# A change to a kernel

A Trainium2 kernel in Tile. Each change is traced through the code before it is run; then its result is given, and at the end why.

## The inputs

From the reference program:

~~~python
D_MODEL = 1024
BATCH = 1
SEQ = 256
DEPTH = 1
SSM_WIDTH = D_MODEL // 2
SSM_GROUP = 16
SSM_GROUPS = SSM_WIDTH // SSM_GROUP
SSM_STATE = 64
DT_MIN = 1e-3
DT_MAX = 1e-1
ATTN_HEADS = 8
HEAD_DIM = 64
ATTN_WIDTH = ATTN_HEADS * HEAD_DIM
MOBA_BLOCK = 256
MOBA_TOPK = 3
Q_CHUNK = 16
D_FF = 4 * D_MODEL
RMS_EPS = 1e-6
NEG_INF = -1e30
IN_COLS = SSM_WIDTH + 3 * ATTN_WIDTH + 2 * D_MODEL
kernel_name = "hybrid_s5_moba_gated_block"
_drawn_inputs = setup_inputs
def setup_inputs(seed: int = 0) -> dict:
    key = jax.random.key(seed)
    ks = jax.random.split(key, 24)
    f32 = jnp.float32
    def nrm(k, shape, scale):
        return jax.random.normal(k, shape, f32) * scale
    def gain(k):
        return 1.0 + 0.01 * jax.random.normal(k, (DEPTH, D_MODEL), f32)
    x = jax.random.normal(ks[0], (BATCH, SEQ, D_MODEL), f32)
    lam_re = -0.5 + 0.01 * jax.random.normal(ks[1], (DEPTH, SSM_GROUPS, SSM_STATE), f32)
    lam_im = (math.pi * jnp.arange(SSM_STATE, dtype=f32))[None, None, :] \
        + 0.01 * jax.random.normal(ks[2], (DEPTH, SSM_GROUPS, SSM_STATE), f32)
    log_dt = jax.random.uniform(ks[3], (DEPTH, SSM_GROUPS), f32,
                                minval=math.log(DT_MIN), maxval=math.log(DT_MAX))
    return {
        "x": x,
        "g_pre_mix": gain(ks[4]),
        "w_in": nrm(ks[5], (DEPTH, D_MODEL, IN_COLS), D_MODEL ** -0.5),
        "lam_re": lam_re,
        "lam_im": lam_im,
        "log_dt": log_dt,
        "b_re": nrm(ks[6], (DEPTH, SSM_GROUPS, SSM_STATE, SSM_GROUP), (2 * SSM_GROUP) ** -0.5),
        "b_im": nrm(ks[7], (DEPTH, SSM_GROUPS, SSM_STATE, SSM_GROUP), (2 * SSM_GROUP) ** -0.5),
        "c_re": nrm(ks[8], (DEPTH, SSM_GROUPS, SSM_GROUP, SSM_STATE), (2 * SSM_STATE) ** -0.5),
        "c_im": nrm(ks[9], (DEPTH, SSM_GROUPS, SSM_GROUP, SSM_STATE), (2 * SSM_STATE) ** -0.5),
        "d_skip": nrm(ks[10], (DEPTH, SSM_WIDTH), 1.0),
        "w_glu": nrm(ks[11], (DEPTH, SSM_WIDTH, SSM_WIDTH), SSM_WIDTH ** -0.5),
        "b_glu": nrm(ks[12], (DEPTH, SSM_WIDTH), 0.01),
        "w_branch_a": nrm(ks[13], (DEPTH, SSM_WIDTH, D_MODEL), SSM_WIDTH ** -0.5),
        "w_branch_b": nrm(ks[14], (DEPTH, ATTN_WIDTH, D_MODEL), ATTN_WIDTH ** -0.5),
        "w_out": nrm(ks[15], (DEPTH, D_MODEL, D_MODEL), D_MODEL ** -0.5),
        "g_post_mix": gain(ks[16]),
        "g_pre_ffn": gain(ks[17]),
        "w_ff1": nrm(ks[18], (DEPTH, D_MODEL, D_FF), D_MODEL ** -0.5),
        "w_ff2": nrm(ks[19], (DEPTH, D_FF, D_MODEL), D_FF ** -0.5),
        "g_post_ffn": gain(ks[20]),
    }
def setup_inputs(seed=0):
    import zlib
    import numpy as np
    out = dict(_drawn_inputs(seed))
    spreads = {}
    factors = {'g_pre_mix': 5.971,
     'lam_re': 200.0,
     'b_glu': 62.422,
     'g_post_mix': 200.0,
     'g_pre_ffn': 200.0,
     'g_post_ffn': 200.0,
     'lam_im': 35.56,
     'log_dt': 40.056,
     'b_re': 50.28,
     'b_im': 50.416,
     'c_re': 50.008,
     'c_im': 49.168}
    for name, (base, spread) in spreads.items():
        noise = np.random.default_rng([zlib.crc32(name.encode()), seed]).standard_normal(out[name].shape)
        drawn = base * np.exp(spread * noise) if base else spread * noise
        out[name] = __import__('jax').numpy.asarray(drawn.astype(out[name].dtype))
    for name, factor in factors.items():
        out[name] = (out[name] * factor).astype(out[name].dtype)
    return out
~~~

## The kernel

This version passes the check below.

~~~python
from contextlib import ExitStack
import numpy as np
import concourse.bass as bass
import concourse.tile as tile
from concourse import mybir
from concourse._compat import with_exitstack
F32 = mybir.dt.float32
F32R = mybir.dt.float32r
I32 = mybir.dt.int32
AF = mybir.ActivationFunctionType
ALU = mybir.AluOpType
AX = mybir.AxisListType
PSUM = bass.MemoryType.PSUM
P = 128
T = 256
D = 1024
KT = D // P
NI = 16
L = 4
NB = T // L
EPS = 1e-6
NEG = -1e30
MAGIC = 12582912.0
TWO_PI = 6.283185307179586
C1 = 6.28125
C2 = 0.0019350051879882812
C3 = 3.019916e-07
C23 = TWO_PI - C1
PI_IN = 3.1415925
NOSYNC = mybir.DependencyInfo(mybir.DependencyClass.NoSync, mybir.DependencyReason.DATA)
HALVES = ((slice(0, 64), slice(0, 16)), (slice(64, 128), slice(16, 32)))
def bcast(t, n):
    return t.unsqueeze(2).to_broadcast([P, t.shape[1], n])
def interleave(*gens):
    gens = list(gens)
    while gens:
        for g in list(gens):
            if next(g, "end") == "end":
                gens.remove(g)
def pair_b(t):
    return t.unsqueeze(1).to_broadcast([P, 2, T])
class Background:
    def __init__(self):
        self.tasks = []
        self.now = 0
    def add(self, gen):
        self.tasks.append([gen, 0])
    def run(self, budget):
        self.now += 1
        for t in list(self.tasks):
            first = True
            while (budget > 0 or first) and t[1] <= self.now:
                first = False
                c = next(t[0], None)
                if c is None:
                    self.tasks.remove(t)
                    break
                if isinstance(c, tuple):
                    t[1] = self.now + c[1]
                else:
                    budget -= c
    def done(self, gen):
        return all(t[0] is not gen for t in self.tasks)
    def finish(self, gen):
        for t in list(self.tasks):
            if t[0] is gen:
                for _ in gen:
                    pass
                self.tasks.remove(t)
@with_exitstack
def tile_hybrid_block(ctx, tc, a, out, taps=None):
    nc = tc.nc
    taps = taps or {}
    def after(later, earlier):
        tc.add_manual_dep(later.ins, earlier.ins.name, NOSYNC, reason="order")
    def tap(name, t):
        if name in taps:
            nc.sync.dma_start(out=taps[name], in_=t)
    const = ctx.enter_context(tc.tile_pool(name="const", bufs=1))
    wts = ctx.enter_context(tc.tile_pool(name="wts", bufs=1))
    small = ctx.enter_context(tc.tile_pool(name="small", bufs=2))
    ps_acc = ctx.enter_context(tc.tile_pool(name="ps_acc", bufs=4, space=PSUM))
    ps_aux = ctx.enter_context(tc.tile_pool(name="ps_aux", bufs=4, space=PSUM))
    def acc():
        t = ps_acc.tile([P, 2, T], F32, name="acc")
        return t
    def aux(shape=(P, 2, T)):
        t = ps_aux.tile(list(shape), F32, name="aux", tag="aux")
        return t
    W_IN = ("ssm", "k", "q", "v", "ga0", "ga1", "gb0", "gb1")
    srcs = {n: a["w_in"][c] for c, n in enumerate(W_IN)}
    srcs.update(glu=a["w_glu"], ba0=a["w_ba"][0], ba1=a["w_ba"][1], bb0=a["w_bb"][0], bb1=a["w_bb"][1],
                wo0=a["w_out"][0], wo1=a["w_out"][1])
    G = 8
    for g in range(G):
        srcs["ff1_%d" % g] = a["w_ff1"][g]
        srcs["ff2_%d" % g] = a["w_ff2"][g]
    order = list(W_IN) + ["bb0", "glu", "bb1", "ba0", "ba1", "wo0", "wo1", "ff1_0"]
    for g in range(1, G):
        order += ["ff1_%d" % g, "ff2_%d" % (g - 1)]
    order.append("ff2_%d" % (G - 1))
    pieces = []
    for n in order:
        flat = srcs[n].rearrange("p k n -> p (k n)")
        pieces += [flat[:, c:c + 1024] for c in range(0, flat.shape[1], 1024)]
    RAW, HL, BUDGET = 3, 5, 1.6
    raws, hls = [], []
    bg = Background()
    state = {"i": 0}
    def load(upto):
        while len(raws) < min(upto, len(pieces)):
            j = len(raws)
            raw = wts.tile([P, 1024], F32, name="w_raw", bufs=RAW)
            raws.append(raw)
            for c in ((0, 512), (512, 1024)) if j == 0 else ((0, 1024),):
                nc.sync.dma_start(out=raw[:, c[0]:c[1]], in_=pieces[j][:, c[0]:c[1]])
    def split_piece(upto):
        while len(hls) < min(upto, len(pieces)):
            j = len(hls)
            load(j + 1)
            hi, lo = hl_tiles()
            nc.scalar.activation(hi, raws[j], AF.Copy)
            nc.vector.tensor_sub(lo, raws[j], hi.bitcast(F32))
            load(j + 1 + RAW)
    def hl_tiles():
        hi = wts.tile([P, 1024], F32R, name="w_hi", bufs=HL)
        lo = wts.tile([P, 1024], F32R, name="w_lo", bufs=HL)
        hls.append((hi, lo))
        return hi, lo
    def split_half(j, h):
        hi, lo = hl_tiles() if h == 0 else hls[j]
        cs = slice(512 * h, 512 * h + 512)
        nc.scalar.activation(hi[:, cs], raws[j][:, cs], AF.Copy)
        nc.vector.tensor_sub(lo[:, cs], raws[j][:, cs], hi[:, cs].bitcast(F32))
    def piece(budget=BUDGET, ahead=3):
        i = state["i"]
        state["i"] += 1
        split_piece(i + 1 + ahead)
        bg.run(budget)
        return hls[i]
    def three(o, wh, wl, xh, xl, start, stop):
        nc.tensor.matmul(o, lhsT=wh, rhs=xh, start=start, stop=False)
        nc.tensor.matmul(o, lhsT=wh, rhs=xl, start=False, stop=False)
        nc.tensor.matmul(o, lhsT=wl, rhs=xh, start=False, stop=stop)
    def chunk(kts, xh, xl, get=acc, budget=BUDGET, tail=False):
        ps = [get(), get()]
        for kp in range(kts // 2):
            hi, lo = piece(budget)
            last = kp == kts // 2 - 1
            km = ([(k2, m) for m in range(4) for k2 in range(2)] if tail and last
                  else [(k2, m) for k2 in range(2) for m in range(4)])
            for k2, m in km:
                kt = 2 * kp + k2
                ws = slice(512 * k2 + P * m, 512 * k2 + P * m + P)
                three(ps[m // 2][:, m % 2, :], hi[:, ws], lo[:, ws], xh[:, kt, :], xl[:, kt, :],
                      start=(kt == 0 and m % 2 == 0), stop=(kt == kts - 1 and m % 2 == 1))
        return ps
    spar = const.tile([P, 3, NI], F32, name="spar")
    cols = const.tile([P, 36], F32, name="cols")
    shp = const.tile([P, 448], F32, name="shp")
    dsk = const.tile([32, NI, 32], F32, name="dsk")
    nc.scalar.dma_start(out=cols, in_=a["cols"])
    nc.scalar.dma_start(out=spar, in_=a["spar"])
    nc.gpsimd.dma_start(out=shp, in_=a["shp"])
    nc.gpsimd.dma_start(out=dsk, in_=a["dskip"])
    g_pre, g_post, g_pre_f, g_post_f = (cols[:, 8 * i:8 * i + 8] for i in range(4))
    b_glu = cols[:, 32:36]
    ident = shp[:, 0:128]
    mask = shp[:, 128:384]
    aidx = shp[:, 384:448]
    ones = const.tile([P, 2], F32, name="ones")
    nc.vector.memset(ones, 1.0)
    mhalf = const.tile([P, 2], F32, name="mhalf")
    nc.vector.memset(mhalf, -0.5)
    half_pi = const.tile([P, 1], F32, name="half_pi")
    nc.vector.memset(half_pi, 1.5707963267948966)
    warm = const.tile([P, 1], F32, name="warm")
    nc.scalar.activation(warm, half_pi, AF.Sin)
    def add_sums(ss, sq, first, last):
        for tt in range(2):
            nc.tensor.matmul(ss[:, tt:tt + 1], lhsT=sq[:, tt * P:(tt + 1) * P], rhs=ones[:, 0:1],
                             start=(first and tt == 0), stop=(last and tt == 1))
    def rstd_col(ss):
        ms = small.tile([P, 2], F32, name="ms")
        nc.vector.tensor_scalar(ms, ss, 1.0 / D, EPS, op0=ALU.mult, op1=ALU.add)
        rc = small.tile([P, 2], F32, name="rc", bufs=1)
        nc.gpsimd.tensor_tensor(rc, ms, mhalf, op=ALU.pow)
        return rc
    def rstd_rows(rc, get=None):
        pb = (get or aux)()
        for tt in range(2):
            nc.tensor.matmul(pb[:, 0, tt * P:(tt + 1) * P], lhsT=rc[:, tt:tt + 1].to_broadcast([P, P]),
                             rhs=ident, start=(tt == 0), stop=(tt == 1))
        return pb[:, 0, :]
    def split(hi, lo, src):
        nc.scalar.activation(hi, src, AF.Copy)
        nc.vector.tensor_sub(lo, src, hi.bitcast(F32))
    gates = ctx.enter_context(tc.tile_pool(name="gates", bufs=1))
    sg = [gates.tile([P, KT, T], F32, name="sg%d" % i) for i in range(2)]
    phase1 = ExitStack()
    qkv = phase1.enter_context(tc.tile_pool(name="qkv", bufs=1))
    qT = qkv.tile([P, 4, T], F32, name="qT")
    kT = qkv.tile([P, 4, T], F32, name="kT")
    v_tok = qkv.tile([P, 2, 512], F32, name="v_tok")
    u = qkv.tile([P, 4, L, NB], F32, name="u", tag="uv")
    xh = qkv.tile([P, KT, T], F32R, name="xh")
    xl = qkv.tile([P, KT, T], F32R, name="xl")
    att = Attention(nc, phase1.enter_context(tc.tile_pool(name="att", bufs=1)), mask, ident, aux)
    s5_pool = ExitStack()
    sp = s5_pool.enter_context(tc.tile_pool(name="s5", bufs=1))
    s5 = S5(nc, sp, aux, ident, aidx, half_pi, dsk, sg[1], tap)
    s5.load(a["bc"])
    xT = sp.tile([P, KT, T], F32, name="xT", tag="Tl")
    nc.sync.dma_start(out=xT[:, 0, :], in_=a["x"][:, 0, :])
    load(1)
    nc.sync.dma_start(out=xT[:, 1, :], in_=a["x"][:, 1, :])
    for j in range(1, 4):
        nc.sync.dma_start(out=xT[:, 2 * j:2 * j + 2, :], in_=a["x"][:, 2 * j:2 * j + 2, :])
        load(j + 1 if j < 3 else 3)
    xw = sp.tile([P, 2, 2, T], F32, name="xw", tag="tA")
    xsum = xw[:, 0]
    def x_tile(kt):
        nc.scalar.activation(xh[:, kt, :], xT[:, kt, :], AF.Copy, scale=g_pre[:, kt:kt + 1])
        nc.vector.scalar_tensor_tensor(xl[:, kt, :], in0=xT[:, kt, :], scalar=g_pre[:, kt:kt + 1],
                                       in1=xh[:, kt, :].bitcast(F32), op0=ALU.mult, op1=ALU.subtract)
    def x_square(j):
        sq = xw[:, 1] if j else xsum
        x2 = xT[:, 2 * j:2 * j + 2, :]
        nc.gpsimd.tensor_tensor(sq, x2, x2, op=ALU.mult)
        if j:
            nc.gpsimd.tensor_tensor(xsum, xsum, sq, op=ALU.add)
    x_tile(0)
    split_half(0, 0)
    x_tile(1)
    split_half(0, 1)
    for j in range(4):
        x_square(j)
        s5.zero(j)
        if 0 < j < 3:
            x_tile(2 * j)
            x_tile(2 * j + 1)
            split_piece(j + 1)
        if j == 1:
            s5.exp_dt(spar)
    s5.angles()
    x_tile(6)
    x_tile(7)
    def x_norm():
        yield "lag", 3
        ss = aux((P, 2))
        for m in range(2):
            add_sums(ss, xsum[:, m, :], first=(m == 0), last=(m == 1))
        state["rs_c"] = rstd_col(ss)
        yield 0.1
    rs_b = small.tile([P, T], F32, name="rs_b", tag="rs_b", bufs=1)
    xn_task = x_norm()
    bg.add(xn_task)
    yv = {}
    def s5_first():
        s5.sines()
        yield "lag", 2
        s5.powers()
        yield "lag", 1
        yield from s5.matrices(sp.tile([P, 2, NI, 32], F32, name="B0", tag="Tl"))
        yield from s5.rotation(0)
        yield from s5.rotation(1)
    first_task = s5_first()
    bg.add(first_task)
    ps = chunk(KT, xh, xl)
    bg.finish(xn_task)
    rs_c = state["rs_c"]
    nc.scalar.activation(rs_b, rstd_rows(rs_c), AF.Copy)
    for m in range(4):
        nc.vector.tensor_tensor(u[:, m].rearrange("p b a -> p a b"),
                                ps[m // 2][:, m % 2, :].rearrange("p (a b) -> p a b", b=L),
                                rs_b.rearrange("p (a b) -> p a b", b=L), op=ALU.mult)
    tap("u", u)
    def s5_rest():
        for q in range(4):
            for be in range(4):
                nc.sync.dma_start(out=s5.U4[32 * be:32 * be + 32, q::4, :],
                                  in_=u[32 * q:32 * q + 32, :, 3 - be, :])
                if be % 2 and q < 2:
                    yield "lag", 1
        while not bg.done(first_task):
            yield "lag", 1
        yield "lag", 3
        yield from s5.transposes()
        yield from s5.states(0)
        yield from s5.local()
        yield from s5.outputs(0)
        yield from s5.states(1)
        yield from s5.outputs(1)
        yield "lag", 2
        yv["v"] = v = qkv.tile([P, 4, L, NB], F32, name="v", tag="uv")
        for b in range(4):
            for q in range(4):
                nc.sync.dma_start(out=v[32 * q:32 * q + 32, :, b, :], in_=s5.y[32 * b:32 * b + 32, q::4, :])
            yield 1.0
    s5_task = s5_rest()
    bg.add(s5_task)
    def evac(dst, ps):
        for j in range(2):
            nc.vector.tensor_tensor(dst[:, 2 * j:2 * j + 2, :], ps[j], pair_b(rs_b), op=ALU.mult)
    evac(kT, chunk(KT, xh, xl))
    evac(qT, chunk(KT, xh, xl))
    att_task = att.run(qT, kT, v_tok)
    bg.add(att_task)
    pv = [acc(), acc()]
    pvf = [t.rearrange("p a b -> p (a b)") for t in pv]
    for kp in range(4):
        hi, lo = piece()
        for k2 in range(2):
            kt = 2 * kp + k2
            ws = slice(512 * k2, 512 * k2 + 512)
            for tt in range(2):
                ts = slice(tt * P, tt * P + P)
                nc.tensor.matmul(pvf[tt], lhsT=xh[:, kt, ts], rhs=hi[:, ws], start=(kt == 0), stop=False)
                nc.tensor.matmul(pvf[tt], lhsT=xh[:, kt, ts], rhs=lo[:, ws], start=False, stop=False)
                nc.tensor.matmul(pvf[tt], lhsT=xl[:, kt, ts], rhs=hi[:, ws], start=False, stop=(kt == KT - 1))
    for tt in range(2):
        nc.scalar.activation(v_tok[:, tt, :], pvf[tt], AF.Copy, scale=rs_c[:, tt:tt + 1])
    def gate(g, c):
        ps = chunk(KT, xh, xl)
        for j in range(2):
            s = sg[g][:, 4 * c + 2 * j:4 * c + 2 * j + 2, :]
            nc.vector.tensor_tensor(s, ps[j], pair_b(rs_b), op=ALU.mult)
    def sigmoid(g, c):
        for j in range(2):
            s = sg[g][:, 4 * c + 2 * j:4 * c + 2 * j + 2, :]
            nc.scalar.activation(s, s, AF.Sigmoid)
    for g in range(2):
        for c in range(2):
            gate(g, c)
    bg.finish(s5_task)
    bg.finish(att_task)
    s5_pool.close()
    yb_h, yb_l = att.yb_h, att.yb_l
    v = yv["v"]
    tap("vT", v)
    mid = phase1.enter_context(tc.tile_pool(name="mid", bufs=1))
    v_h = mid.tile([P, 4, T], F32R, name="v_h")
    v_l = mid.tile([P, 4, T], F32R, name="v_l")
    ya_h = mid.tile([P, 4, T], F32R, name="ya_h")
    ya_l = mid.tile([P, 4, T], F32R, name="ya_l")
    mg_h = mid.tile([P, KT, T], F32R, name="mg_h")
    mg_l = mid.tile([P, KT, T], F32R, name="mg_l")
    vf = v.rearrange("p m b a -> p m (b a)")
    for j in range(2):
        js = slice(2 * j, 2 * j + 2)
        split(v_h[:, js, :], v_l[:, js, :], vf[:, js, :])
    def branch_b(c):
        pb = chunk(4, yb_h, yb_l)
        for j in range(2):
            s = sg[1][:, 4 * c + 2 * j:4 * c + 2 * j + 2, :]
            nc.vector.tensor_tensor(s, pb[j], s, op=ALU.mult)
    sigmoid(1, 0)
    branch_b(0)
    sigmoid(1, 1)
    ps = chunk(4, v_h, v_l)
    sigmoid(0, 0)
    sigmoid(0, 1)
    for m in range(4):
        sgl = mid.tile([P, L, NB], F32, name="sgl", bufs=2)
        nc.scalar.activation(sgl.rearrange("p b a -> p (b a)"), ps[m // 2][:, m % 2, :], AF.Sigmoid,
                             bias=b_glu[:, m:m + 1])
        nc.vector.tensor_tensor(sgl, sgl, v[:, m], op=ALU.mult)
        split(ya_h[:, m, :].rearrange("p (a b) -> p b a", b=L),
              ya_l[:, m, :].rearrange("p (a b) -> p b a", b=L), sgl)
    branch_b(1)
    for c in range(2):
        pa = chunk(4, ya_h, ya_l)
        for j in range(2):
            ms = slice(4 * c + 2 * j, 4 * c + 2 * j + 2)
            nc.vector.tensor_tensor(sg[0][:, ms, :], pa[j], sg[0][:, ms, :], op=ALU.mult)
            nc.vector.tensor_tensor(sg[0][:, ms, :], sg[0][:, ms, :], sg[1][:, ms, :], op=ALU.add)
            split(mg_h[:, ms, :], mg_l[:, ms, :], sg[0][:, ms, :])
    mix, xres = sg[1], sg[0]
    nc.sync.dma_start(out=xres, in_=a["x"])
    msum = small.tile([P, T], F32, name="msum", bufs=1)
    def square_sums(ss, m, src, dst, g):
        sq = small.tile([P, T], F32, name="sq1", bufs=3)
        nc.scalar.activation(sq, src, AF.Square)
        if dst is not None:
            nc.scalar.activation(dst, src, AF.Copy, scale=g[:, m:m + 1])
        if m == 0:
            nc.gpsimd.tensor_copy(msum, sq)
        elif m < 6:
            nc.gpsimd.tensor_tensor(msum, msum, sq, op=ALU.add)
        else:
            if m == 6:
                add_sums(ss, msum, first=True, last=False)
            add_sums(ss, sq, first=False, last=(m == 7))
    ss = None
    for c in range(2):
        ps = chunk(KT, mg_h, mg_l, tail=(c == 1))
        if c == 1:
            ss = aux((P, 2))
        for m in range(4):
            square_sums(ss, 4 * c + m, ps[m // 2][:, m % 2, :], mix[:, 4 * c + m, :], g_post)
    rm = rstd_rows(rstd_col(ss))
    phase1.close()
    ffn = ctx.enter_context(tc.tile_pool(name="ffn", bufs=1))
    hf = ffn.tile([P, KT, T], F32, name="hf")
    h_h = ffn.tile([P, KT, T], F32R, name="h_h")
    h_l = ffn.tile([P, KT, T], F32R, name="h_l")
    def residual(m):
        nc.vector.tensor_tensor(mix[:, m, :], mix[:, m, :], rm, op=ALU.mult)
        eng = nc.gpsimd if m else nc.vector
        eng.tensor_tensor(hf[:, m, :], mix[:, m, :], xres[:, m, :], op=ALU.add)
    def weigh(m):
        nc.scalar.activation(h_h[:, m, :], hf[:, m, :], AF.Copy, scale=g_pre_f[:, m:m + 1])
        nc.vector.scalar_tensor_tensor(h_l[:, m, :], in0=hf[:, m, :], scalar=g_pre_f[:, m:m + 1],
                                       in1=h_h[:, m, :].bitcast(F32), op0=ALU.mult, op1=ALU.subtract)
    for m in range(3):
        residual(m)
    for m in range(KT):
        weigh(m)
        if m + 3 < KT:
            residual(m + 3)
    rh_b = small.tile([P, T], F32, name="rh_b", tag="rs_b", bufs=1)
    def ff_norm():
        ss = acc()[:, 0, 0:2]
        for m in range(6):
            square_sums(ss, m, hf[:, m, :], None, None)
        yield "lag", 2
        for m in (6, 7):
            square_sums(ss, m, hf[:, m, :], None, None)
        yield "lag", 1
        rc = rstd_col(ss)
        yield "lag", 1
        nc.scalar.activation(rh_b, rstd_rows(rc, acc), AF.Copy)
    def ff1(g):
        return chunk(KT, h_h, h_l, get=aux)
    def hidden(ps):
        f_h = ffn.tile([P, 4, T], F32R, name="f_h", bufs=2)
        f_l = ffn.tile([P, 4, T], F32R, name="f_l", bufs=2)
        for j in range(2):
            js = slice(2 * j, 2 * j + 2)
            r = ffn.tile([P, 2, T], F32, name="r", bufs=2)
            nc.vector.scalar_tensor_tensor(r, in0=ps[j], scalar=0.0, in1=pair_b(rh_b),
                                           op0=ALU.max, op1=ALU.mult)
            nc.scalar.activation(f_h[:, js, :], r, AF.Square)
            nc.gpsimd.tensor_tensor(r, r, r, op=ALU.mult)
            nc.vector.tensor_sub(f_l[:, js, :], r, f_h[:, js, :].bitcast(F32))
        return f_h, f_l
    def ff2(g, f_h, f_l):
        last = g == G - 1
        ws = [piece() for _ in range(4)] if last else None
        for k, m in ([(k, m) for m in range(8) for k in range(4)] if last
                     else [(k, m) for k in range(4) for m in range(8)]):
            if not last and m == 0:
                hi, lo = piece()
            elif last:
                hi, lo = ws[k]
            s = slice(P * m, P * m + P)
            three(po[m // 2][:, m % 2, :], hi[:, s], lo[:, s], f_h[:, k, :], f_l[:, k, :],
                  start=(g == 0 and k == 0 and m % 2 == 0), stop=(last and k == 3 and m % 2 == 1))
    norm_task = ff_norm()
    ps = ff1(0)
    bg.add(norm_task)
    ps1 = ff1(1)
    bg.finish(norm_task)
    po = [acc() for _ in range(4)]
    f = hidden(ps)
    for g in range(1, G):
        if g > 1:
            ps1 = ff1(g)
        ff2(g - 1, *f)
        f = hidden(ps1)
    ff2(G - 1, *f)
    fg = sg[0]
    ss = aux((P, 2))
    for m in range(KT):
        square_sums(ss, m, po[m // 2][:, m % 2, :], fg[:, m, :], g_post_f)
    rf = rstd_rows(rstd_col(ss))
    for m in range(KT):
        nc.vector.tensor_tensor(fg[:, m, :], fg[:, m, :], rf, op=ALU.mult)
        eng = nc.gpsimd if m % 2 else nc.vector
        eng.tensor_tensor(fg[:, m, :], fg[:, m, :], hf[:, m, :], op=ALU.add)
        if m % 2:
            nc.sync.dma_start(out=out[:, m - 1:m + 1, :], in_=fg[:, m - 1:m + 1, :])
class S5:
    def __init__(self, nc, sp, aux, ident, aidx, half_pi, dsk, spare, tap):
        self.nc, self.sp, self.aux, self.ident, self.aidx, self.tap = nc, sp, aux, ident, aidx, tap
        self.half_pi, self.dsk, self.spare, self.E = half_pi, dsk, spare, {}
        self.U4 = sp.tile([P, NI, NB], F32, name="U4")
        self.bc = sp.tile([P, 4, NI, 16], F32, name="bc", tag="bcy")
        self.B4 = [sp.tile([P, NI, 4, 32], F32, name="B4%d" % j) for j in range(2)]
        self.CA = [sp.tile([P, NI, 5, 32], F32, name="CA%d" % j) for j in range(2)]
        self.cnt = 0
    def zero(self, part):
        self.nc.gpsimd.memset((self.B4 + self.CA)[part], 0.0)
    def load(self, bc):
        self.nc.gpsimd.dma_start(out=self.bc, in_=bc)
    def sm(self, dt=F32):
        self.cnt += 1
        t = self.sp.tile([P, NI], dt, name="sm%d" % self.cnt)
        return t
    def ts(self, o, i, s1, s2, o0, o1):
        self.nc.vector.tensor_scalar(o, i, s1, s2, op0=o0, op1=o1)
    def tt(self, o, x, y, op, eng=None):
        (eng or self.nc.vector).tensor_tensor(o, x, y, op=op)
    def stt(self, o, x, c, y, o0, o1):
        self.nc.vector.scalar_tensor_tensor(o, in0=x, scalar=c, in1=y, op0=o0, op1=o1)
    def exp(self, o, x):
        sm, ts, tt, stt = self.sm, self.ts, self.tt, self.stt
        xc, n, r, p, h, s1, s2 = sm(), sm(), sm(), sm(), sm(), sm(I32), sm(I32)
        yield ts(xc, x, -104.0, 89.0, ALU.max, ALU.min)
        yield ts(n, xc, 1.4426950408889634, MAGIC, ALU.mult, ALU.add)
        yield ts(n, n, MAGIC, None, ALU.subtract, ALU.bypass)
        yield stt(r, n, -0.693359375, xc, ALU.mult, ALU.add)
        yield ts(h, n, 0.5, MAGIC, ALU.mult, ALU.add)
        yield stt(r, n, 2.12194440e-4, r, ALU.mult, ALU.add)
        yield ts(h, h, MAGIC, None, ALU.subtract, ALU.bypass)
        yield ts(p, r, 1.0 / 5040, None, ALU.mult, ALU.bypass)
        yield tt(n, n, h, ALU.subtract)
        yield stt(p, p, 1.0 / 720, r, ALU.add, ALU.mult)
        yield ts(s1, h, 127.0, 8388608.0, ALU.add, ALU.mult)
        yield stt(p, p, 1.0 / 120, r, ALU.add, ALU.mult)
        yield ts(s2, n, 127.0, 8388608.0, ALU.add, ALU.mult)
        for c in (1.0 / 24, 1.0 / 6, 0.5, 1.0):
            yield stt(p, p, c, r, ALU.add, ALU.mult)
        yield stt(o, p, 1.0, s1.bitcast(F32), ALU.add, ALU.mult)
        yield tt(o, o, s2.bitcast(F32), ALU.mult)
    def exp_dt(self, spar):
        self.lr, self.li, ldt = spar[:, 0, :], spar[:, 1, :], spar[:, 2, :]
        self.den, t0 = self.sm(), self.sm()
        self.dt = self.sm()
        def den():
            yield self.tt(self.den, self.lr, self.lr, ALU.mult)
            yield self.tt(t0, self.li, self.li, ALU.mult)
            yield self.tt(self.den, self.den, t0, ALU.add)
            yield self.nc.vector.reciprocal(self.den, self.den)
        interleave(self.exp(self.dt, ldt), den())
    def angles(self):
        sm, ts, tt, stt = self.sm, self.ts, self.tt, self.stt
        x, th, k, self.ph, self.mag = sm(), sm(), sm(), sm(), sm()
        psi, kk, self.hi, self.lo, self.r4 = sm(), sm(), sm(), sm(), sm()
        ph, hi = self.ph, self.hi
        def reduce():
            yield ts(k, th, 1.0 / TWO_PI, MAGIC, ALU.mult, ALU.add)
            yield ts(k, k, MAGIC, None, ALU.subtract, ALU.bypass)
            yield stt(ph, k, -C1, th, ALU.mult, ALU.add)
            yield stt(ph, k, -C2, ph, ALU.mult, ALU.add)
            yield stt(ph, k, -C3, ph, ALU.mult, ALU.add)
            yield ts(ph, ph, PI_IN, -PI_IN, ALU.min, ALU.max)
            yield ts(kk, ph, 4.0 / TWO_PI, MAGIC, ALU.mult, ALU.add)
            yield ts(kk, kk, MAGIC, None, ALU.subtract, ALU.bypass)
            yield ts(psi, ph, 4.0, None, ALU.mult, ALU.bypass)
            yield stt(psi, kk, -C1, psi, ALU.mult, ALU.add)
            yield stt(psi, kk, -C23, psi, ALU.mult, ALU.add)
            yield ts(hi, psi, 12288.0, None, ALU.add, ALU.bypass)
            yield ts(hi, hi, 12288.0, None, ALU.subtract, ALU.bypass)
            yield tt(self.lo, psi, hi, ALU.subtract)
        tt(th, self.li, self.dt, ALU.mult)
        tt(x, self.lr, self.dt, ALU.mult)
        interleave(reduce(), self.exp(self.mag, x))
        tt(self.r4, self.mag, self.mag, ALU.mult)
        tt(self.r4, self.r4, self.r4, ALU.mult)
    def sines(self):
        nc, sm = self.nc, self.sm
        self.sh, self.ch, ab = sm(), sm(), sm()
        nc.scalar.activation(self.sh, self.ph, AF.Sin, scale=0.5)
        nc.scalar.activation(ab, self.ph, AF.Abs)
        nc.scalar.activation(self.ch, ab, AF.Sin, scale=-0.5, bias=self.half_pi)
    def powers(self):
        sm, ts, tt, stt = self.sm, self.ts, self.tt, self.stt
        self.are = are = self.sp.tile([P, 5, NI], F32, name="are")
        self.aim = aim = self.sp.tile([P, 5, NI], F32, name="aim")
        cs, sn = sm(), sm()
        nr, t0, t1, cre, cim = sm(), sm(), sm(), sm(), sm()
        lr, li, den = self.lr, self.li, self.den
        stt(cs, self.sh, -2.0, self.sh, ALU.mult, ALU.mult)
        stt(sn, self.sh, 2.0, self.ch, ALU.mult, ALU.mult)
        stt(are[:, 1], cs, 1.0, self.mag, ALU.add, ALU.mult)
        tt(aim[:, 1], self.mag, sn, ALU.mult)
        def coef():
            yield ts(nr, are[:, 1], -1.0, None, ALU.add, ALU.bypass)
            yield tt(t1, aim[:, 1], li, ALU.mult)
            yield tt(cre, nr, lr, ALU.mult)
            yield tt(cim, aim[:, 1], lr, ALU.mult)
            yield tt(cre, cre, t1, ALU.add)
            yield tt(t0, nr, li, ALU.mult)
            yield tt(cre, cre, den, ALU.mult)
            yield tt(cim, cim, t0, ALU.subtract)
            yield tt(cim, cim, den, ALU.mult)
        def power(d):
            x0, x1 = d // 2, d - d // 2
            t2, t3, t4, t5 = sm(), sm(), sm(), sm()
            yield tt(t2, are[:, x0], are[:, x1], ALU.mult)
            yield tt(t3, aim[:, x0], aim[:, x1], ALU.mult)
            yield tt(t4, are[:, x0], aim[:, x1], ALU.mult)
            yield tt(t5, aim[:, x0], are[:, x1], ALU.mult)
            yield tt(are[:, d], t2, t3, ALU.subtract)
            yield tt(aim[:, d], t4, t5, ALU.add)
        interleave(coef(), power(2))
        interleave(power(3), power(4))
        self.cre, self.cim = cre, cim
    def matrices(self, B0):
        nc, sp, tt = self.nc, self.sp, self.tt
        G = nc.gpsimd
        are, aim, cre, cim, B4, CA = self.are, self.aim, self.cre, self.cim, self.B4, self.CA
        br, bi, cr, ci = (self.bc[:, j] for j in range(4))
        V = nc.vector
        w1 = sp.tile([P, 4, NI, 16], F32, name="w1", tag="tC")
        w2 = self.spare[:, 0:2, :].rearrange("p s (i c) -> p s i c", c=16)
        bbr, bbi = w1[:, 0], w1[:, 1]
        tmp = {G: (w1[:, 2], w1[:, 3]), V: (w2[:, 0], w2[:, 1])}
        def combine(eng, o, x, ax, y, ay, op, swap=False):
            p0, p1 = tmp[eng]
            tt(p0, x, bcast(ax, 16), ALU.mult, eng)
            tt(p1, y, bcast(ay, 16), ALU.mult, eng)
            if swap:
                p0, p1 = p1, p0
            if len(o) == 1:
                tt(o[0], p0, p1, op, eng)
            else:
                for d, (pp, cc) in zip(o, HALVES):
                    tt(d, p0[pp], p1[pp], op, eng)
        def halves(t, be):
            return [t[pp, :, be, cc] for pp, cc in HALVES]
        nci = ci
        nc.scalar.activation(nci, ci, AF.Copy, scale=-1.0)
        combine(G, [bbr], br, cre, bi, cim, ALU.subtract)
        combine(V, [bbi], bi, cre, br, cim, ALU.add)
        for j, src in ((0, cr), (1, nci)):
            for d, (pp, cc) in zip(halves(CA[j], 0), HALVES):
                nc.scalar.activation(d, src[pp], AF.Copy)
        yield 1.0
        self.B0 = [B0[:, j] for j in range(2)]
        for j, src in ((0, bbr), (1, bbi)):
            for d, (pp, cc) in zip(halves(B4[j], 0), HALVES):
                nc.scalar.activation(d, src[pp], AF.Copy)
            nc.scalar.activation(self.B0[j], B4[j][:, :, 0, :], AF.Copy)
        for be in (1, 2, 3):
            combine(G, halves(B4[0], be), bbr, are[:, be], bbi, aim[:, be], ALU.subtract)
            combine(V, halves(B4[1], be), bbi, are[:, be], bbr, aim[:, be], ALU.add)
            yield 1.4
        for d in (1, 2, 3, 4):
            combine(G, halves(CA[0], d), cr, are[:, d], nci, aim[:, d], ALU.add)
            combine(V, halves(CA[1], d), cr, aim[:, d], nci, are[:, d], ALU.subtract, swap=True)
            yield 1.4
    def transposes(self):
        nc, B4 = self.nc, self.B4
        self.y = self.sp.tile([P, NI, NB], F32, name="y", tag="bcy")
        self.B4T = B4T = [t.rearrange("p i b c -> p i (b c)") for t in B4]
        for i4 in range(4):
            for j in range(2):
                tp = self.aux((P, 4, P))
                for i in range(4):
                    nc.tensor.transpose(tp[:, i, :], B4T[j][:, 4 * i4 + i, :], self.ident)
                nc.scalar.activation(B4T[j][:, 4 * i4:4 * i4 + 4, :], tp, AF.Copy)
            yield 0.6
        self.tap("B4T0", B4T[0])
    def local(self):
        nc, CA = self.nc, self.CA
        pt = self.aux((P, 4, P))
        for ct in range(4):
            for j in range(3):
                for q in range(4):
                    ii = 4 * ct + q
                    o = pt[32 * q:32 * q + 32, ct, :]
                    if j < 2:
                        nc.tensor.matmul(o, lhsT=self.B0[j][:, ii, :],
                                         rhs=CA[j][:, ii, 0:4, :].rearrange("p d c -> p (d c)"),
                                         start=(ct == 0 and j == 0), stop=False)
                    else:
                        nc.tensor.matmul(o[:, 0:32], lhsT=self.ident[0:32, 0:32], rhs=self.dsk[:, ii, :],
                                         start=False, stop=(ct == 3))
        self.Tl = Tl = self.sp.tile([P, NI, 4, 32], F32, name="Tl", tag="Tl")
        tm = self.spare[:, 0:2, :].rearrange("p s (t n) -> p (s t) n", n=P)
        nc.gpsimd.memset(Tl, 0.0)
        nc.scalar.activation(tm, pt, AF.Copy)
        yield "lag", 1
        pt4 = tm.rearrange("p t (d c) -> p t d c", c=32)
        for q in range(4):
            for be in range(4):
                nc.gpsimd.tensor_copy(Tl[32 * be:32 * be + 32, q::4, 3 - be:4, :],
                                      pt4[32 * q:32 * q + 32, :, 0:1 + be, :])
            yield 0.5
    def rotation(self, hf):
        nc, sp, ts = self.nc, self.sp, self.ts
        V, G = nc.vector, nc.gpsimd
        H = NI // 2
        hi, lo, r4 = (t[:, hf * H:hf * H + H] for t in (self.hi, self.lo, self.r4))
        ab3 = self.aidx.unsqueeze(1).to_broadcast([P, H, NB])
        if hf:
            Er, Ei, R = (self.spare[:, 2 * j:2 * j + 2, :].rearrange("p s (h a) -> p (s h) a", a=NB)
                         for j in (1, 2, 3))
        else:
            Er, Ei, R = (sp.tile([P, H, NB], F32, name=n) for n in ("Er", "Ei", "R"))
        self.E[hf] = Er, Ei, R
        wA = sp.tile([P, 2, H, NB], F32, name="wA", tag="tA")
        wB = sp.tile([P, 2, H, NB], F32, name="wB", tag="tB")
        ang, rnd, alo = wA[:, 0], wA[:, 1], wB[:, 0]
        V.tensor_tensor(alo, ab3, bcast(lo, NB), op=ALU.mult)
        V.tensor_tensor(ang, ab3, bcast(hi, NB), op=ALU.mult)
        yield 1.2
        V.tensor_tensor(rnd, ang, alo, op=ALU.add)
        ts(rnd, rnd, 1.0 / TWO_PI, MAGIC, ALU.mult, ALU.add)
        ts(rnd, rnd, MAGIC, None, ALU.subtract, ALU.bypass)
        yield 1.2
        V.scalar_tensor_tensor(ang, in0=rnd, scalar=-C1, in1=ang, op0=ALU.mult, op1=ALU.add)
        V.scalar_tensor_tensor(ang, in0=rnd, scalar=-C23, in1=ang, op0=ALU.mult, op1=ALU.add)
        yield 1.2
        V.tensor_tensor(ang, ang, alo, op=ALU.add)
        ts(ang, ang, PI_IN, -PI_IN, ALU.min, ALU.max)
        V.memset(R[:, :, 0:1], 0.0)
        V.tensor_copy(R[:, :, 1:], bcast(r4, NB - 1))
        yield "lag", 1
        nc.scalar.activation(Ei, ang, AF.Sin)
        nc.scalar.activation(ang, ang, AF.Abs)
        nc.scalar.activation(Er, ang, AF.Sin, scale=-1.0, bias=self.half_pi)
        yield 0.1
    def states(self, hf):
        nc, sp, aux, U4 = self.nc, self.sp, self.aux, self.U4
        V = nc.vector
        G = nc.gpsimd if hf else nc.vector
        H = NI // 2
        S = [aux((P, H, NB)), aux((P, H, NB))]
        for j in range(2):
            for i in range(H):
                nc.tensor.matmul(S[j][:, i, :], lhsT=self.B4T[j][:, hf * H + i, :], rhs=U4[:, hf * H + i, :],
                                 start=(i == 0), stop=(i == H - 1))
        yield "lag", 1
        er, ei, R = self.E[hf]
        wt, pt, zt = (sp.tile([P, 2, H, NB], F32, name="wpz" + n, tag="t" + n) for n in "ABC")
        w, p, z = ([t[:, j] for j in range(2)] for t in (wt, pt, zt))
        V.tensor_tensor(w[0], S[0], er, op=ALU.mult)
        V.tensor_tensor(p[0], S[1], ei, op=ALU.mult)
        G.tensor_tensor(w[0], w[0], p[0], op=ALU.add)
        yield 1.2 if hf else 1.8
        V.tensor_tensor(w[1], S[1], er, op=ALU.mult)
        V.tensor_tensor(p[1], S[0], ei, op=ALU.mult)
        G.tensor_tensor(w[1], w[1], p[1], op=ALU.subtract)
        yield ("lag", 1) if hf else 1.8
        for j in range(2):
            V.tensor_tensor_scan(z[j].rearrange("p i a -> p (i a)"), R.rearrange("p i a -> p (i a)"),
                                 w[j].rearrange("p i a -> p (i a)"), 0.0, op0=ALU.mult, op1=ALU.add)
        yield 1.3
        self.X = X = [sp.tile([P, H, NB + 1], F32, name="X%d" % j) for j in range(2)]
        for j in range(2):
            V.memset(X[j][:, :, 0:1], 0.0)
        V.tensor_tensor(w[0], z[0], er, op=ALU.mult)
        V.tensor_tensor(p[0], z[1], ei, op=ALU.mult)
        G.tensor_tensor(X[0][:, :, 1:], w[0], p[0], op=ALU.subtract)
        yield 1.2 if hf else 1.8
        V.tensor_tensor(w[1], z[1], er, op=ALU.mult)
        V.tensor_tensor(p[1], z[0], ei, op=ALU.mult)
        G.tensor_tensor(X[1][:, :, 1:], w[1], p[1], op=ALU.add)
        yield ("lag", 2) if hf else 1.8
        self.tap("X%d" % hf, X[0])
    def outputs(self, hf):
        nc, CA, U4 = self.nc, self.CA, self.U4
        H = NI // 2
        py = self.aux((P, H, NB))
        for i in range(H):
            ii = hf * H + i
            nc.tensor.matmul(py[:, i, :], lhsT=self.Tl[:, ii].rearrange("p b c -> p (b c)"), rhs=U4[:, ii, :],
                             start=(i == 0), stop=False)
        for i in range(H):
            ii = hf * H + i
            for j in range(2):
                nc.tensor.matmul(py[:, i, :], lhsT=CA[j][:, ii, 1:5, :].rearrange("p d c -> p (d c)"),
                                 rhs=self.X[j][:, i, 0:NB], start=False, stop=(i == H - 1 and j == 1))
        nc.scalar.activation(self.y[:, hf * H:hf * H + H, :], py, AF.Gelu_apprx_tanh)
        yield 0.3
class Attention:
    def __init__(self, nc, pool, mask, ident, aux):
        self.nc, self.pool, self.aux, self.ident = nc, pool, aux, ident
        self.mask = (mask[:, P:2 * P], mask)
        self.prob = [pool.tile([P, 4, n], F32, name="prob%d" % i) for i, n in enumerate((P, T))]
        self.pT0 = pool.tile([P, 4, T], F32, name="pT0")
        self.pT1 = pool.tile([P, 4, P], F32, name="pT1")
        self.mx = [pool.tile([P, 4], F32, name="mx%d" % i) for i in range(2)]
        self.sm = [pool.tile([P, 4], F32, name="sm%d" % i) for i in range(2)]
        self.yb_h = pool.tile([P, 4, T], F32R, name="yb_h")
        self.yb_l = pool.tile([P, 4, T], F32R, name="yb_l")
    def scores(self, g, qt):
        nc, n = self.nc, (P, T)[qt]
        sc = [self.aux((P, 2, n)), self.aux((P, 2, n))]
        for e in range(2):
            for par in range(2):
                rows = slice(64 * par, 64 * par + 64)
                nc.tensor.matmul(sc[par][:, e, :], lhsT=self.qT[rows, 2 * g + e, qt * P:qt * P + P],
                                 rhs=self.kT[rows, 2 * g + e, 0:n], start=(e == 0), stop=(e == 1))
        return sc
    def mask_max(self, qt, sc):
        for h in range(4):
            self.nc.vector.tensor_tensor_reduce(
                out=self.prob[qt][:, h, :], in0=sc[h % 2][:, h // 2, :], in1=self.mask[qt], scale=-0.125,
                scalar=3e38, op0=ALU.add, op1=ALU.min, accum_out=self.mx[qt][:, h:h + 1])
    def exp(self, qt):
        for h in range(4):
            p = self.prob[qt][:, h, :]
            self.nc.scalar.activation(p, p, AF.Exp, scale=-1.0, bias=self.mx[qt][:, h:h + 1],
                                      accum_out=self.sm[qt][:, h:h + 1])
    def norm(self, qt):
        self.nc.vector.reciprocal(self.sm[qt], self.sm[qt])
        for h in range(4):
            p = self.prob[qt][:, h, :]
            self.nc.scalar.activation(p, p, AF.Copy, scale=self.sm[qt][:, h:h + 1])
    def transposes(self):
        nc, (p0, p1) = self.nc, self.prob
        for f in range(2):
            tp = self.aux((P, 2, T))
            for e in range(2):
                h = 2 * f + e
                nc.tensor.transpose(tp[:, e, 0:P], p0[:, h, :], self.ident)
                nc.tensor.transpose(tp[:, e, P:T], p1[:, h, 0:P], self.ident)
            nc.scalar.activation(self.pT0[:, 2 * f:2 * f + 2, :], tp, AF.Copy)
        tp = self.aux((P, 4, P))
        for h in range(4):
            nc.tensor.transpose(tp[:, h, :], p1[:, h, P:T], self.ident)
        nc.scalar.activation(self.pT1, tp, AF.Copy)
    def values(self, g, v_tok):
        nc = self.nc
        yp = self.aux((P, 2, T))
        for e in range(2):
            for kt, pT, qs in ((0, self.pT0, slice(0, T)), (1, self.pT1, slice(P, T))):
                for par in range(2):
                    h = 2 * e + par
                    hc = slice(64 * (4 * g + h), 64 * (4 * g + h) + 64)
                    nc.tensor.matmul(yp[64 * par:64 * par + 64, e, qs], lhsT=v_tok[:, kt, hc], rhs=pT[:, h, :],
                                     start=(e == 0 and kt == 0), stop=(e == 1 and kt == 1))
        gs = slice(2 * g, 2 * g + 2)
        nc.scalar.activation(self.yb_h[:, gs, :], yp, AF.Copy)
        nc.vector.tensor_sub(self.yb_l[:, gs, :], yp, self.yb_h[:, gs, :].bitcast(F32))
    def run(self, qT, kT, v_tok):
        self.qT, self.kT = qT, kT
        yield "lag", 1
        for g in range(2):
            sc = self.scores(g, 0)
            yield "lag", 1
            self.mask_max(0, sc)
            if g:
                self.values(g - 1, v_tok)
            sc = self.scores(g, 1)
            yield "lag", 1
            self.exp(0)
            self.mask_max(1, sc)
            yield "lag", 1
            self.norm(0)
            self.exp(1)
            yield "lag", 1
            self.norm(1)
            yield "lag", 1
            self.transposes()
        yield "lag", 1
        self.values(1, v_tok)
def _layout(i):
    f = {k: np.asarray(v)[0] for k, v in i.items()}
    def kxn(w, n):
        k, c = w.shape
        return np.ascontiguousarray(w.reshape(k // P, P, c // n, n).transpose(2, 1, 0, 3))
    def col(v):
        return v.reshape(-1, P).T
    def states(b):
        return b.reshape(NI, P, *b.shape[2:]).swapaxes(0, 1)
    w_in = kxn(f["w_in"], 512)[[0, 2, 1, 3, 4, 5, 6, 7]]
    ldt = np.repeat(f["log_dt"][:, None], 64, axis=1)
    spar = np.stack([states(f["lam_re"]), states(f["lam_im"]), states(ldt)], axis=1)
    bc = np.stack([states(f["b_re"]), states(f["b_im"]),
                   states(f["c_re"].swapaxes(1, 2)), states(f["c_im"].swapaxes(1, 2))], axis=1)
    dskip = np.zeros((32, NI, 32), np.float32)
    for c in range(32):
        dskip[c, :, c] = f["d_skip"].reshape(NI, 32)[:, c]
    shp = np.zeros((P, 448), np.float32)
    shp[:, 0:128] = np.eye(P)
    shp[:, 256:384] = np.where(np.arange(P)[None, :] <= np.arange(P)[:, None], 0.0, NEG)
    shp[:, 384:448] = np.arange(NB)[None, :]
    return {
        "x": np.ascontiguousarray(f["x"].T.reshape(KT, P, T).swapaxes(0, 1)),
        "cols": np.ascontiguousarray(np.concatenate(
            [col(f[k]) for k in ("g_pre_mix", "g_post_mix", "g_pre_ffn", "g_post_ffn", "b_glu")], axis=1)),
        "shp": shp,
        "spar": np.ascontiguousarray(spar),
        "bc": np.ascontiguousarray(bc),
        "dskip": dskip,
        "w_in": w_in,
        "w_glu": kxn(f["w_glu"], 512)[0],
        "w_ba": kxn(f["w_branch_a"], 512),
        "w_bb": kxn(f["w_branch_b"], 512),
        "w_out": kxn(f["w_out"], 512),
        "w_ff1": kxn(f["w_ff1"], 512),
        "w_ff2": np.ascontiguousarray(f["w_ff2"].reshape(8, 4, P, D).swapaxes(1, 2)),
    }
def kernel(**inputs):
    import concourse.bacc as _bacc
    from concourse.bass_utils import run_bass_kernel_spmd as _run
    arrays = {"in_%s_dram" % k: v for k, v in _layout(inputs).items()}
    nc = _bacc.Bacc("TRN2", target_bir_lowering=False, num_devices=1)
    aps = {k[3:-5]: nc.dram_tensor(k, v.shape, mybir.dt.from_np(v.dtype), kind="ExternalInput").ap()
           for k, v in arrays.items()}
    out = nc.dram_tensor("out_0_dram", (P, KT, T), F32, kind="ExternalOutput").ap()
    with tile.TileContext(nc) as tc:
        tile_hybrid_block(tc, aps, out)
    r = _run(nc, [arrays], core_ids=[0])
    got = np.asarray(r.results[0]["out_0_dram"])
    return np.ascontiguousarray(got.swapaxes(0, 1).reshape(D, T).T)[None]
~~~

## The check

Each version is built for the chip and then run in the instruction-level simulator with its race detector on. The run must end, and the outputs must be finite and agree with the reference within bounds. A version can fail by a data race, a semaphore race, a deadlock, NaN or inf, wrong values, a read of memory that it has not written, or a refusal by the build. The simulator fills memory that was never written with NaN and refuses most reads of bytes that still belong to an earlier tile. Tile gives a tile its slot at its first write; tiles of one tag take their slots in the order in which the code first writes them, while other ready work may be reordered; a deadlock over slots is found when the kernel is built. The race detector takes semaphore waits and drains, with what follows from them, as order. Queue order serves between TensorE's matmuls and transposes, except in the row-tile case below; on another engine it does not order a compute instruction's write after an earlier compute instruction's read, whatever the distance. It also counts as data races, when nothing orders them, two engines on one PSUM bank and 32-partition quadrant, reads included; two matmuls from different row tiles of one tiling mode into one bank and quadrant; and two Pool instructions in which different Q7 cores both read or both write the same 16 partitions, the cores being counted from each operand's start partition. A wait on an engine's compute instruction covers its earlier compute instructions. Most reads of SBUF or PSUM bytes last written under another tensor's name are refused, padding included.

## Change 1, to the kernel above

~~~diff
--- before.py
+++ after.py
@@ -103,7 +103,7 @@
     for n in order:
         flat = srcs[n].rearrange("p k n -> p (k n)")
         pieces += [flat[:, c:c + 1024] for c in range(0, flat.shape[1], 1024)]
-    RAW, HL, BUDGET = 3, 5, 1.6
+    RAW, HL, BUDGET = 3, 5, 0.8
     raws, hls = [], []
     bg = Background()
     state = {"i": 0}
~~~

### Trace

1. The single hunk sets `BUDGET` from 1.6 to 0.8. It is the default of `piece` and `chunk` and reaches `bg.run(budget)`. It moves the trace point of the background generators `s5_first` and `s5_rest`, hence the order of `aux` slots (bufs=4), tags `tA`/`tB`/`tC`/`Tl`/`bcy`/`uv`, and accesses to `sg[1]` (`spare`). No tile, shape or operand is new.

2. Rule of `run`: `now` rises by 1 per piece. Each ready task takes one step regardless (`first`), and more while `budget > 0`; a lag ends its turn. Pieces: ssm now 1-4, k 5-8, q 9-12, v 13-16, ga0 17-20, ga1 21-24, gb0 25-28, gb1 29-32.

3. Tasks whose only non-lag step is their last are fixed in time. `x_norm` runs at now 4. `att.run`, added after now 12, is first stepped at 13: scores(0,0) 14, mask_max and scores(0,1) 15, then 16, 17, 18, transposes and scores(1,0) 19, `values(0)` 20, transposes 24, `values(1)` 25. `v_tok` is written after now 16, before 20. `ff_norm` has only lags. These are the same under both budgets.

4. `s5_first` at 0.8: sines 1, powers 3, matrices first step 4. Every later cost (1.4, 1.2) exceeds 0.8, so one step per piece: B4 at 5, 6, 7; CA at 8, 9, 10, 11; rotation(0) at 12, 13, 14, lag at 15, the Sin part (0.1) at 16 and, with 0.7 left, rotation(1) step one at 16; steps 17, 18; lag at 19; Sin part at 20, then the generator ends and the task is removed at 20.

5. `s5_rest` at 0.8: four lags at 5-8, the remaining DMAs at 9, then `while not bg.done(first_task)`. At 20 the first task is already removed, so `yield "lag", 3` wakes it at 23. Now 23: two transposes steps (0.8-0.1 was another piece; here 0.8, 0.2, -0.4). Now 24: two more. Now 25: states(0) matmuls, lag. Now 26: reads `er`/`ei` of half 0 (1.8). Now 27: second pair. Now 28: scans. Now 29, 30: `X`. Now 31: `local`. Now 32: the `Tl` copies for q=0 and q=1 (0.5 each). The rest is traced by `bg.finish(s5_task)`.

6. Which parts of `sg[1]` does S5 borrow? In `rotation(1)`, `Er, Ei, R` are `self.spare[:, 2 * j:2 * j + 2, :]` for j = 1, 2, 3: rows 2:4, 4:6, 6:8. `tm` in `local` is rows 0:2. `gate(1, 0)` writes rows 0:2 and 2:4 after the matmuls of piece 28; `gate(1, 1)` writes rows 4:6 and 6:8 after piece 32. No line forces `s5_task` to finish before those writes; `bg.finish(s5_task)` follows both.

7. The passing schedule at 1.6, for comparison: `s5_first` takes two steps per piece: 4 (1.0, 1.4), 5, 6, 7, rotation(0) 8-9, Sin at 10, rotation(1) ending at 12. `s5_rest` wakes at 15: transposes 15-16, states(0) 16-21, local 22-24, outputs(0) 24, states(1) matmuls 24, reads of `er`/`ei` at 25, scan and first `X` at 26, last `er`/`ei` read at 27. All precede the write after 28, so the budget was what kept the borrowing safe.

8. At 0.8, rows 0:2: `gate(1, 0)` writes the gate after 28, then at 31 `nc.scalar.activation(tm, pt, AF.Copy)` overwrites it. `sigmoid(1, 0)` and `branch_b(0)` then use S5 matrix entries as gate logits for channels 0-255.

9. Rows 2:8: `states(1)` is traced inside `bg.finish`, after both gate writes. `er`, `ei` and `R` then hold gate logits, for groups 16-31.

10. Is this a race or a refused read? All accesses are to one tile, `sg1`, and Tile orders them by trace order with its own semaphores; every byte was last written under that name. Neither report arises.

11. Slot deadlock? `S` of states(0) is allocated at 25 after `yp` of `values(0)`, with readers at 26-27; attention's last `aux`, `values(1)`, follows at 25 and is read at once. At 23-24 each `tp` is read in its own step, and `sc` of 20 is read at 21. No more than three `aux` tiles are open while S5 and attention run. `tA`, `tB`: rotation ends at 20, before states. `y` takes `bcy` at first write, after `bc` reads ended at 11. `xT` to `B0` to `Tl` keeps its order: `B0` reads precede `memset(Tl)`. No cycle forms.

12. Finite or not? `g_pre_mix` near 6 and unit-variance projections give logits of deviation about 6. The scan `z = R*z + w` runs flattened over 8×64 = 512 elements, and the reset `V.memset(R[:, :, 0:1], 0.0)` is overwritten. Mean ln|R| is ln 6 - 0.635, about 1.15, so growth is about e per step; fp32 overflows near e^88.7, after roughly 80 steps. `z` becomes inf, and `w[0] - p[0]` gives inf-inf NaN in `X`. If the run went on, it would pass through `py`, `y`, `v`, the GLU matmul, `w_ba` and `w_out` into every output channel.

13. Forecast: the build should succeed with no race. The `tm` overwrite gives finite wrong gates, but those show only at the final comparison. The overflow in the scan of states(1) is certain on every schedule and is met during the run, so NaN or inf is expected first.

Verdict before the run: it produces NaN or inf (chance of passing: 2 in 100).

### Result

The version produced NaN or inf.

~~~text
NonfiniteError: wpzC_1751 has 14048 nonfinite elements, 21.435546875%
~~~

## Trying a fix

Steps 6, 9 and 12 hold this fault: `wpzC` names the scan output `z`, and 14048 at 21.435546875% means 65536 elements, one 128 by 512 view. A repair must finish `s5_task` before `gate(1, 0)` writes `sg[1]`; this also cures step 8.

~~~diff
--- before.py
+++ after.py
@@ -323,4 +323,6 @@
     def gate(g, c):
         ps = chunk(KT, xh, xl)
+        if g:
+            bg.finish(s5_task)
         for j in range(2):
             s = sg[g][:, 4 * c + 2 * j:4 * c + 2 * j + 2, :]
~~~

All reads and writes of `spare` are now traced before either gate of `sg[1]`, so `R`, `Er`, `Ei` and `tm` stay intact. `BUDGET` remains 0.8. Attention ended at 25, so four `aux` slots serve S5 alone; the two gate tiles wait in `acc`, which S5 never uses. The remaining risk is a slot cycle or a race in the denser order, but the S5 order itself matches the passing kernel. Chance of passing: 91 in 100.

The patched version passed the check.

The run confirms the patch with `BUDGET` at 0.8, though not on a chip. It cures the fault: each borrowed use is traced before the gate writes. It gives up interleaving leftover S5 steps with pieces 29-32. "A repair must finish `s5_task`" is too strong: only uses of `spare` must come first, not `outputs(1)` or the copies into `v`. A separate tile for `spare` would mend it too, space permitting.

## Why change 1 failed

The rule comes from the code: Tile orders accesses to `sg1` as traced, so a gate written before S5's last use of `spare` becomes S5's data, and the zeros of `V.memset(R[:, :, 0:1], 0.0)` are lost. Half 0 keeps `Er`, `Ei`, `R` in its own tiles. At 1.6 pacing alone protected the lines: the last `er`/`ei` read came at piece 26. A chip gets the same wrong order.

The trace in hindsight. Steps 6 and 9 decided it.

Step 7 is one piece late (two at the end of `local`) from "states(0) 16-21, local 22-24": at 1.6, states(0) spans 16-20, `local` 21-22, outputs(0) and the states(1) matmuls 23, first `er`/`ei` reads 24, scan 25, last read 26, not "27". Its conclusion stands.

Step 12, "after roughly 80 steps", ignored the seed: `dt` is at most about e^-92, so growth of about e^180, some 155 steps, is needed, and a zero seed stays zero. Eighty steps in all partitions would leave about 84% nonfinite, far more than the run showed; zero or subnormal `dt` likely explains the gap. The overflow called "certain" in step 13 therefore rested on some group among 16-31 having nonzero `dt`.

The failing run settles that the build finds no slot deadlock and that no race or refused read is reported before the scan. The patched version shows that the budget of 0.8 is harmless once S5 is done with `sg[1]`.

To carry over. When a change alters the pacing of interleaved generators, count the piece at which each borrowed view of another tile (here those of `spare`, which is `sg[1]`) is last used, and compare it with the owner's first write. Tile orders both under one name, so a swap shows only in the values.
